# A change to a kernel

A Trainium2 kernel in raw Bass. Each change is traced through the code before it is run; then its result is given, and at the end why.

## The inputs

From the reference program:

~~~python
D_MODEL = 1024
BATCH = 1
SEQ = 256
DEPTH = 2
ROPE_THETA = 10000.0
NORM_EPS = 1e-6
QBLK = 128
NEG = -1e30
A_HEADS = 6
A_HEAD_DIM = 64
A_CONFIGS = ((128, 1), (512, 4), (2048, 16))
B_HEADS = 6
B_NOPE = 64
B_ROPE = 32
B_V = 64
B_Q_LORA = 384
B_KV_LORA = 128
C_HEADS = 4
C_QK = 32
C_V = 2 * C_QK
C_SUBLN_EPS = 1e-5
A_WIDTH = A_HEADS * A_HEAD_DIM
B_WIDTH = B_HEADS * B_V
C_WIDTH = C_HEADS * C_V
MIX_WIDTH = A_WIDTH + B_WIDTH + C_WIDTH
IN_SPLITS = (A_WIDTH, A_WIDTH, A_WIDTH,
             B_Q_LORA, B_KV_LORA, B_ROPE,
             C_HEADS * 2 * C_QK, C_HEADS * 2 * C_QK, C_WIDTH)
IN_COLS = int(sum(IN_SPLITS))
D_FF = 4 * D_MODEL
DEPTH_2 = 4
N_MIXERS = 3
N_RET = len(range(0, DEPTH_2, N_MIXERS))
N_CF = len(range(1, DEPTH_2, N_MIXERS))
N_SC = len(range(2, DEPTH_2, N_MIXERS))
RET_HEADS = 4
RET_DK = D_MODEL // RET_HEADS
RET_VDIM = 2 * D_MODEL
RET_DV = RET_VDIM // RET_HEADS
RET_CHUNK = 128
RET_IN = 2 * D_MODEL + 2 * RET_VDIM
ROPE_BASE = 10000.0
def setup_inputs(seed=0):
    out = dict(first_inputs(seed))
    for name, value in second_inputs(seed + 1).items():
        if name != "x":
            out[name + "_2"] = value
    return out
def setup_inputs(seed=0):
    import zlib
    import numpy as np
    out = dict(_drawn_inputs(seed))
    spreads = {}
    factors = {'mla_q_norm_g': 7.759,
     'mla_kv_norm_g': 3.167,
     'cf_b_pw1_2': 6.71,
     'cf_b_dw_2': 3.241,
     'cf_ln_b_2': 7.594,
     'cf_b_pw2_2': 4.181}
    for name, (base, spread) in spreads.items():
        noise = np.random.default_rng([zlib.crc32(name.encode()), seed]).standard_normal(out[name].shape)
        drawn = base * np.exp(spread * noise) if base else spread * noise
        out[name] = jnp.asarray(drawn.astype(out[name].dtype))
    for name, factor in factors.items():
        out[name] = (out[name] * factor).astype(out[name].dtype)
    return out
~~~

## The kernel

This version passes the check below. Parts that the changes do not touch are left out, as marked.

~~~python
from contextlib import ExitStack
import math
import concourse.bass as bass
from concourse import mybir
F32 = mybir.dt.float32
F32R = mybir.dt.float32r
I32 = mybir.dt.int32
ALU = mybir.AluOpType
ACT = mybir.ActivationFunctionType
AX = mybir.AxisListType
P = 128
D = 1024
S = 256
NT = S // P
KC = D // P
# ... lines 16 to 30 left out
UQ, UKV, MID_TILE, LATE_TILE, OUT_TILE = 6, 7, 8, 10, 12
# ... lines 32 to 40 left out
AHEAD = 3
VEC_CHUNK = 3
TW = 2048
# ... lines 44 to 70 left out
ALL = "attn mlp1 mlpf mlp2 ret cf sc"
MLP = "mlp1 mlpf mlp2"
POST = "mlp2 ret cf sc"
class Section:
    def __init__(self, index):
        self.kind, self.layer = SECTIONS[index]
        self.index = index
        self.tile0 = sum(TILES[k] for k, _ in SECTIONS[:index])
        self.tiles = TILES[self.kind]
    def slot(self, c):
        return (self.tile0 + c) % RING
    def fill(self, c, i=0):
        return i + (self.tile0 + c) // RING
class Stage:
    def __init__(self, sem, incs):
        self.sem = sem
        self.base = [sum(incs.get(k, 0) for k, _ in SECTIONS[:i]) for i in range(len(SECTIONS) + 1)]
    def at(self, sec, n):
        v = n + self.base[sec.index]
        return max(v, 0) if isinstance(v, int) else v
class Chain:
    def __init__(self, eng, sem):
        self.eng, self.sem, self.n = eng, sem, 0
# ... lines 94 to 100 left out
def build(nc, a, out):
    ctx = ExitStack()
    with ctx:
# ... lines 104 to 122 left out
        row = sb("row", [P, D])
# ... lines 124 to 129 left out
        ps = ctx.enter_context(nc.psum_tensor("ps", [P, 8, 512], F32))
# ... lines 131 to 139 left out
        tmp, tmp2 = region(15360, 1024), region(0, 1024)
# ... lines 141 to 179 left out
        cbias = region(7680, D)
        chh = region(8704, NT, D)
# ... lines 182 to 186 left out
        ss, ms, rstd, r2 = st[:, 0:2], st[:, 2:4], st[:, 4:6], st[:, 6:8]
# ... lines 188 to 201 left out
        used = [sem(f"used{i}") for i in range(RING)]
        x_half = Stage(sem("x_half"), times(4, ALL))
        xf_half = Stage(sem("xf_half"), times(4, "mlpf"))
        fin_ss = Stage(sem("fin_ss"), times(2, "mlpf"))
        fin_rs = Stage(sem("fin_rs"), times(2, "mlpf"))
        ss_ready = Stage(sem("ss_ready"), times(2, ALL))
        rstd_ready = Stage(sem("rstd_ready"), times(2, "attn ret cf sc"))
        r2_ready = Stage(sem("r2_ready"), times(1, MLP))
        scale_rows = Stage(sem("scale_rows"), times(1, "cf sc"))
        scale_sb = Stage(sem("scale_sb"), times(1, "cf sc"))
# ... lines 212 to 215 left out
        wu_ready = Stage(sem("wu_ready"), times(1, MLP + " cf sc"))
        wu_sb = Stage(sem("wu_sb"), times(2, "cf sc"))
        uT_ready = Stage(sem("uT_ready"), times(2, MLP + " cf sc"))
        evac_a = Stage(sem("evac_a"), {"attn": 6, "ret": 8})
        evac_v = Stage(sem("evac_v"), {"attn": 6, "ret": 4})
        feed_T = Stage(sem("feed_T"), {"attn": 1, "ret": 8, "cf": 8})
        feed_hi = Stage(sem("feed_hi"), {**times(16, MLP), "attn": 7, "ret": 8, "cf": 8, "sc": 4})
        feed_lo = Stage(sem("feed_lo"), {**times(16, MLP), "attn": 7, "ret": 8, "cf": 8, "sc": 4})
        row_in = Stage(sem("row_in"), times(16, POST + " mlpf"))
        acc_ready = Stage(sem("acc_ready"), times(3, ALL))
        post_sq = Stage(sem("post_sq"), times(4, POST))
# ... lines 227 to 241 left out
        rope_done = Stage(sem("rope_done"), {"ret": 2 * RH})
# ... lines 243 to 261 left out
        qk_low = Stage(sem("qk_low"), {"ret": 2 * RH})
        qk_sum = Stage(sem("qk_sum"), {"ret": 2 * RH})
        cs_scaled = Stage(sem("cs_scaled"), {"ret": 1})
        cs_turned = Stage(sem("cs_turned"), {"ret": 1})
        cs_sb = Stage(sem("cs_sb"), {"ret": 1})
        decay_in = Stage(sem("decay_in"), {"ret": 16})
        ret_scores = Stage(sem("ret_scores"), {"ret": RH})
        ret_decayed = Stage(sem("ret_decayed"), {"ret": RH})
        ret_pv = Stage(sem("ret_pv"), {"ret": RH})
        gn_var = Stage(sem("gn_var"), {"ret": RH, "cf": 2})
        gn_rs = Stage(sem("gn_rs"), {"ret": RH, "cf": 2})
        gn_shift = Stage(sem("gn_shift"), {"ret": RH, "cf": 2})
        y_normed = Stage(sem("y_normed"), {"ret": RH, "cf": 2})
        y_gated = Stage(sem("y_gated"), {"ret": RH})
# ... lines 276 to 280 left out
        conv_e = Stage(sem("conv_e"), {"cf": KC + 2})
        conv_a = Stage(sem("conv_a"), {"cf": KC + 2})
# ... lines 283 to 287 left out
        hh_ready = Stage(sem("hh_ready"), {"cf": 4})
        gates_sb = Stage(sem("gates_sb"), {"sc": 8})
        z_done = Stage(sem("z_done"), {"sc": 4})
        y_ready = Stage(sem("y_ready"), {"sc": 4})
# ... lines 292 to 392 left out
        def tiles_of(sec):
            l = sec.layer
            if sec.kind in ("mlp1", "mlpf", "mlp2"):
                first = sec.kind != "mlp2"
# ... lines 397 to 436 left out
            elif sec.kind == "sc":
# ... lines 438 to 451 left out
        def _(sp):
            def load(sec, c, view):
                slot = sec.slot(c)
                sp.wait_ge(lo_ready[slot], sec.fill(c))
# ... lines 456 to 473 left out
            last = sections[-1]
            for t in range(NT):
                for h in range(2):
                    c = slice(h * 512, (h + 1) * 512)
                    sp.wait_ge(x_half.sem, x_half.at(last, 2 * t + h + 1))
# ... lines 479 to 481 left out
        def _(pe):
            def tile_ready(sec, c):
                slot = sec.slot(c)
                pe.wait_ge(lo_ready[slot], sec.fill(c) + 1)
# ... lines 486 to 493 left out
            def feed_x(prev, sec, t):
                if t == 1 and sec.index > 0:
                    pe.wait_ge(xT_lo.sem, xT_lo.at(sec, KC))
                for h in range(2):
                    if prev is not None:
                        pe.wait_ge(x_half.sem, x_half.at(prev, 2 * t + h + 1))
                    for c in range(4 * h, 4 * h + 4):
# ... lines 501 to 508 stand in the diff
                return three(ps[:, bank, off:off + n], xT_h[:, kc, t * P:(t + 1) * P], xT_l[:, kc, t * P:(t + 1) * P],
                             w_hi[:, slot, wsl], w_lo[:, slot, wsl], start, stop)
            def very_first_group(sec):
                for h in range(2):
                    for t in range(NT):
                        for kl in range(4):
                            if h == 0 and kl == 0:
                                pe.wait_ge(first_lo, 1)
                            elif h == 1 or kl == 2:
                                tile_ready(sec, h)
                            ins = wide_part(sec, h, t, 4 * h + kl, 512, slice(kl * 512, (kl + 1) * 512), t, 0,
                                            h == 0 and kl == 0, h == 1 and kl == 3)
                    ins.then_inc(used[sec.slot(h)], 1)
            def first_group(prev, sec):
                if sec.index == 0:
                    very_first_group(sec)
                    return
                for t in range(NT):
# ... lines 527 to 540 stand in the diff
                    n, cols = 256 * (w1 - w0), slice(kc * 256, (kc + 1) * 256)
                    return three(ps[:, t, off:off + n].rearrange("p (j n) -> p j n", n=256), xT_h[:, kc, t * P:(t + 1) * P], xT_l[:, kc, t * P:(t + 1) * P],
                                 w_hi[:, w0:w1, cols], w_lo[:, w0:w1, cols], kc == 0, stop)
# ... lines 544 to 550 stand in the diff
                            part(t, kc, b, b + 1, 256, True).then_inc(used[b], 1)
                        else:
# ... lines 553 to 560 stand in the diff
                    ins = pe.transpose(ps[:, 3, t * P:(t + 1) * P], rstd[:, t:t + 1].to_broadcast([P, P]), ident[:])
                ins.then_inc(scale_rows.sem, 1)
            def turn_ups(sec, t, src, ready):
                ready()
                for j in range(2):
                    for c in range(2):
                        at = (2 * j + c) * P
# ... lines 568 to 570 left out
            def wide(sec, c, n, h, bank0):
                slot = tile_ready(sec, c)
                for kl in range(4):
                    kc = 4 * h + kl
                    for t in range(NT):
                        wsl = slice(kl * n, kl * n + n)
                        ins = three(ps[:, bank0 + t, 0:n], xT_h[:, kc, t * P:(t + 1) * P], xT_l[:, kc, t * P:(t + 1) * P],
                                    w_hi[:, slot, wsl], w_lo[:, slot, wsl], kc == 0, kc == KC - 1)
                ins.then_inc(used[slot], 1)
            def up(sec, bank, c, between=None):
                slot = tile_ready(sec, c)
                for f in range(2):
                    if f == 1 and between:
                        between()
                    for kc in range(KC):
                        wsl = slice(kc * 256 + f * P, kc * 256 + (f + 1) * P)
                        ins = three(ps[:, bank, f * S:(f + 1) * S], w_hi[:, slot, wsl], w_lo[:, slot, wsl],
                                    xT_h[:, kc, :], xT_l[:, kc, :], kc == 0, kc == KC - 1)
                ins.then_inc(used[slot], 1)
            def up_halves(sec, k, c, between=None):
                slot = tile_ready(sec, c)
                for f in range(2):
# ... lines 593 to 595 left out
                    for kc in range(KC):
                        wsl = slice(kc * 256 + f * P, kc * 256 + (f + 1) * P)
                        both = xT[:, kc, :, :].rearrange("p a b -> p (a b)")
                        if kc == 0:
                            pe.matmul(ps[:, bank, :], w_hi[:, slot, wsl], both, start=True, stop=False)
                        pe.matmul(ps[:, bank, 0:S], w_lo[:, slot, wsl], xT_h[:, kc, :], start=False, stop=False)
                        if kc > 0:
                            ins = pe.matmul(ps[:, bank, :], w_hi[:, slot, wsl], both, start=False, stop=kc == KC - 1)
# ... lines 604 to 612 left out
            def down(sec, k, c, first=False):
                pe.wait_ge(feed_lo.sem, feed_lo.at(sec, k + 1))
                slot = tile_ready(sec, c)
                for cc in range(2):
                    for t in range(NT):
                        for h in range(2):
                            ins = down_part(slot, k % 2, cc, t, h, first and cc == 0, False)
                ins.then_inc(used[slot], 1)
            def last_downs(sec, k, c, then, late=False):
                if late:
                    parts = [(0, 0, 0), (0, 0, 1), (0, 1, 0), (1, 0, 0), (1, 0, 1), (1, 1, 0), (0, 1, 1), (1, 1, 1)]
                else:
                    parts = [(i, t, h) for t in range(NT) for h in range(2) for i in range(2)]
                for i, t, h in parts:
                    if t == 0 and h == 0:
                        pe.wait_ge(feed_lo.sem, feed_lo.at(sec, k + i + 1))
# ... lines 629 to 634 stand in the diff
                        if i == 0:
# ... lines 636 to 642 stand in the diff
                        ins = pe.transpose(ps[:, 4 + k % 2, c * S + t * P:c * S + (t + 1) * P],
                                           src[:, t, (2 * at + c) * P:(2 * at + c + 1) * P], ident[:])
                ins.then_inc(feed_T.sem, 1)
            def mlp(prev, sec, then):
                first_ups(prev, sec)
                turn_ups(sec, 0, usq, lambda: pe.wait_ge(sq_done.sem, sq_done.at(sec, 1)))
                up_halves(sec, 2, 2, lambda: turn_ups(sec, 1, usq, lambda: pe.wait_ge(sq_done.sem, sq_done.at(sec, 2))))
                down(sec, 0, 3, first=True)
# ... lines 651 to 657 left out
                last_downs(sec, STEPS - 2, 30, then)
            def attn(prev, sec, then):
                first_group(prev, sec)
                def turn_rows():
                    pe.wait_ge(rows_in, 16 * len(row_loads))
                    for c in range(KC):
# ... lines 664 to 795 left out
                def late_chunk(i):
                    for kc in (2 * (i % 4), 2 * (i % 4) + 1):
                        c, first = LATE_TILE + kc // 4, kc % 4 * 512 + 256 * (i // 4)
# ... lines 799 to 873 left out
                for h in range(2):
                    late_out(1, 1, 0, h, True).then_inc(acc_ready.sem, 1)
                for h in range(2):
# ... lines 877 to 883 left out
                    if h == 0:
                        ins.then_inc(acc_ready.sem, 1)
# ... lines 886 to 888 left out
            def ret(prev, sec, then):
# ... lines 890 to 972 left out
            def cf(prev, sec, then):
# ... lines 974 to 1029 left out
                def out_half(t, k):
                    slot = tile_ready(sec, 8 + k)
                    pe.wait_ge(feed_lo.sem, feed_lo.at(sec, 4 * t + k + 1))
                    if t == 1 and k == 3:
                        then(False)
                    for cc in range(2):
                        lh, ll = half_step(u_h, k)[:, cc, :], half_step(u_l, k)[:, cc, :]
                        for h in range(2):
# ... lines 1038 to 1040 left out
                            if k == 3 and cc == 1 and not (t == 1 and h == 1):
                                ins.then_inc(acc_ready.sem, 1)
                    if t == 1:
                        ins.then_inc(used[slot], 1)
                    elif k < 3:
# ... lines 1046 to 1052 left out
                pe.wait_ge(conv_a.sem, conv_a.at(sec, conv_at(7, 1)))
                back_late(1)
                out_half(0, 1)
                out_half(0, 2)
                pe.wait_ge(y_normed.sem, y_normed.at(sec, 2))
                for k in range(4):
                    turn_half(1, k)
# ... lines 1060 to 1066 stand in the diff
                        m = 3 * j + q
                        if m >= 4:
                            jj, qq = divmod(m - 4, 3)
                            if qq == 2:
                                pe.wait_ge(z_done.sem, z_done.at(sec, jj + 1))
                            else:
                                pe.wait_ge(gates_sb.sem, gates_sb.at(sec, 2 * jj + qq + 1))
# ... lines 1074 to 1080 left out
                down(sec, 0, SC_OUT[0], first=True)
# ... lines 1082 to 1084 left out
                last_downs(sec, 2, SC_OUT[2], then, True)
            pe.wait_ge(ident_in, 16)
            pe.wait_ge(first_g_in, 16)
            pe.transpose(ps[:, 0, 0:KC], tmp[0:KC, 0:P], ident[0:KC, 0:KC]).then_inc(first_T, 1)
            for t in range(NT):
                pe.wait_ge(x_in[t], 16)
                feed_x(None, sections[0], t)
            for _ in range(5):
                pe.matmul(ps[:, 1, 0:P], ident[:], ident[:], start=True, stop=True)
            for prev, sec in pairs:
# ... lines 1095 to 1101 stand in the diff
        def _(act):
            def prepare(sec, c):
                if sec.tile0 + c + AHEAD >= N_TILES:
                    return
                slot, fill = sec.slot(c + AHEAD), sec.fill(c + AHEAD)
                act.wait_ge(raw_in[slot], fill * 16 + 16)
                act.wait_ge(used[slot], fill)
                act.activation(w_hi[:, slot, :], w_raw[:, slot, :], ACT.Copy).then_inc(hi_ready[slot], 1)
            def prepare_first():
                act.wait_ge(raw_in[0], 16)
                act.activation(w_hi[:, 0, 0:TW // 2], w_raw[:, 0, 0:TW // 2], ACT.Copy).then_inc(first_hi, 1)
                act.activation(w_hi[:, 0, TW // 2:TW], w_raw[:, 0, TW // 2:TW], ACT.Copy).then_inc(hi_ready[0], 1)
            def prepare_half(sec, c, i):
                if sec.tile0 + c + AHEAD >= N_TILES:
                    return
                slot, fill, part = sec.slot(c + AHEAD), sec.fill(c + AHEAD), slice(i * TW // 2, (i + 1) * TW // 2)
                if i == 0:
                    act.wait_ge(raw_in[slot], fill * 16 + 16)
                    act.wait_ge(used[slot], fill)
                    act.activation(w_hi[:, slot, part], w_raw[:, slot, part], ACT.Copy)
                else:
                    act.activation(w_hi[:, slot, part], w_raw[:, slot, part], ACT.Copy).then_inc(hi_ready[slot], 1)
            def load_row(sec):
                i = sec.layer
                src = (a["final_g"].rearrange("(a n) -> a n", a=1) if sec.kind == "mlpf"
                       else a["norm_g_2"][i, 3:4] if sec.kind == "mlp2" else a["norm_g_2"][i, 1:2])
                act.dma_start(row[:], src.to_broadcast([P, D])).then_inc(row_in.sem, 16)
            def sum_added(prev, t):
                if prev.kind in POST.split():
                    for h in range(2):
                        b = 2 * t + h
                        act.wait_ge(post_sq.sem, post_sq.at(prev, b - 1))
                        if prev.kind == "cf":
                            act.wait_ge(hh_ready.sem, hh_ready.at(prev, b + 1))
                            src = chh[:, t, h * 512:(h + 1) * 512]
                        elif b < 3:
                            act.wait_ge(acc_ready.sem, acc_ready.at(prev, b + 1))
                            src = ps[:, b, :]
                        else:
                            act.wait_ge(used[prev.slot(prev.tiles - 1)], prev.fill(prev.tiles - 1) + 1)
                            src = ps[:, b, :]
                        scale = r2[:, t:t + 1] if prev.kind == "mlp2" else 1.0
                        act.activation(two(junk)[:, h, :], src, ACT.Square, scale=scale, accum_out=pss[:, b:b + 1]).then_inc(post_sq.sem, 1)
                if prev.kind == "mlpf":
                    act.wait_ge(xf_half.sem, xf_half.at(prev, 2 * t + 2))
                    act.activation(junk, x[:, t, :], ACT.Square, accum_out=fss[:, t:t + 1]).then_inc(fin_ss.sem, 1)
            def sum_x(prev, sec, t):
                if prev is not None:
                    act.wait_ge(x_half.sem, x_half.at(prev, 2 * t + 2))
                act.wait_ge(ss_ready.sem, ss_ready.at(sec, t))
                act.activation(junk, x[:, t, :], ACT.Square, accum_out=ss[:, t:t + 1]).then_inc(ss_ready.sem, 1)
            def feed_x(sec, t):
                for c in range(KC):
                    if c % 2 == 0:
                        act.wait_ge(xT_ready.sem, xT_ready.at(sec, 4 * t + (2 * (c // 4) + 2 if sec.index == 0 and t == 1 else c // 2 + 1)))
                    act.activation(xT_h[:, c, t * P:(t + 1) * P], xT_bank(sec, c, t), ACT.Copy,
                                   scale=norm_gain(sec, c)).then_inc(xT_hi.sem, 1)
            def begin(prev, sec):
                for t in range(NT):
                    if prev is not None and not (prev.kind == "cf" and t == 0):
                        sum_added(prev, t)
                    if sec is None:
                        continue
                    if t == 1 and sec.kind in ("cf", "sc"):
                        act.wait_ge(post_sq.sem, post_sq.at(prev, 4))
# ... lines 1167 to 1184 left out
                if sec.kind not in ("attn", "mlp1"):
                    if prev is not None:
                        act.wait_ge(x_half.sem, x_half.at(prev, 4))
                    load_row(sec)
            def mlp(prev, sec):
                begin(prev, sec)
                for t in range(NT):
                    if t == 0:
                        act.wait_ge(wu_ready.sem, wu_ready.at(sec, 1))
                    else:
                        act.wait_ge(used[sec.slot(1)], sec.fill(1) + 1)
# ... lines 1196 to 1203 left out
                for k in range(2, STEPS):
                    act.wait_ge(used[sec.slot(2 * k - 2)], sec.fill(2 * k - 2) + 1)
# ... lines 1206 to 1210 left out
                    act.wait_ge(used[sec.slot(2 * k - 1)], sec.fill(2 * k - 1) + 1)
# ... lines 1212 to 1214 left out
            def evac(sec, g, n=512):
                tile = 2 * g + 3 if sec.kind == "attn" and g >= 3 else 2 * g + 1
                act.wait_ge(used[sec.slot(tile)], sec.fill(tile) + 1)
# ... lines 1218 to 1234 left out
            def attn(prev, sec):
# ... lines 1236 to 1261 left out
                for t in range(NT):
                    if t == 0:
                        act.wait_ge(uq_ready.sem, uq_ready.at(sec, 1))
                    else:
                        act.wait_ge(used[sec.slot(UQ)], sec.fill(UQ) + 1)
# ... lines 1267 to 1278 left out
                for s in range(STAGES):
# ... lines 1280 to 1302 left out
                    if m is not None and m >= C_MAPS and m % 2:
                        i = pv_of(set_of(m))
                        act.wait_ge(pv_ready.sem, pv_ready.at(sec, i + 1))
                        if i == CH + 5:
                            act.wait_ge(used[sec.slot(OUT_TILE)], sec.fill(OUT_TILE) + 1)
                        act.activation(pair_out(i)[0], ps[:, 7, 0:S], ACT.Copy).then_inc(feed_hi.sem, 1)
                    if s == 12:
                        act.wait_ge(pv_sb.sem, pv_sb.at(sec, CH))
                        act.activation(tmp[:, 0:512], mixed.rearrange("p t n -> p (t n)"), ACT.Square).then_inc(sub_sq.sem, 1)
# ... lines 1312 to 1316 left out
                    if s == 15:
                        act.wait_ge(used[sec.slot(LATE_TILE + 1)], sec.fill(LATE_TILE + 1) + 1)
# ... lines 1319 to 1326 left out
            def ret(prev, sec):
# ... lines 1328 to 1347 left out
                for n in range(2 * RH):
                    act.wait_ge(used[sec.slot(8 + n)], sec.fill(8 + n) + 1)
# ... lines 1350 to 1364 left out
                def high(k):
                    act.wait_ge(feed_T.sem, feed_T.at(sec, k + 1))
                    if k >= 2:
                        act.wait_ge(used[sec.slot(24 + k - 2)], sec.fill(24 + k - 2) + 1)
# ... lines 1369 to 1383 left out
            def cf(prev, sec):
# ... lines 1385 to 1388 left out
                for t in range(NT):
                    if t == 0:
                        act.wait_ge(wu_ready.sem, wu_ready.at(sec, 1))
                    else:
                        act.wait_ge(used[sec.slot(1)], sec.fill(1) + 1)
# ... lines 1394 to 1435 left out
                def high(t, k):
# ... lines 1437 to 1448 left out
                    elif t == 1:
                        act.wait_ge(acc_ready.sem, acc_ready.at(sec, 2))
# ... lines 1451 to 1457 left out
                act.dma_start(cbias, a["cf_b_pw2_2"].to_broadcast([P, D])).then_inc(bias_in.sem, 16)
# ... lines 1459 to 1467 left out
            def sc(prev, sec):
                def high(k):
                    act.wait_ge(y_ready.sem, y_ready.at(sec, k + 1))
                    if k >= 2:
                        act.wait_ge(used[sec.slot(SC_OUT[k - 2])], sec.fill(SC_OUT[k - 2]) + 1)
                    act.activation(u_h[:, k % 2, :, :], sy[:, k % 2, :, :], ACT.Copy).then_inc(feed_hi.sem, 1)
                begin(prev, sec)
                for t in range(NT):
                    if t == 0:
                        act.wait_ge(wu_ready.sem, wu_ready.at(sec, 1))
                    else:
                        act.wait_ge(used[sec.slot(1)], sec.fill(1) + 1)
# ... lines 1480 to 1486 left out
                for n in range(15):
# ... lines 1488 to 1493 left out
                    if q < 2:
                        if n < 2:
                            act.wait_ge(uT_ready.sem, uT_ready.at(sec, n + 1))
                        else:
                            act.wait_ge(used[sec.slot(n)], sec.fill(n) + 1)
# ... lines 1499 to 1509 left out
            act.dma_start(tmp[0:KC, 0:P], a["ln1_g"][0].rearrange("(c p) -> c p", p=P)).then_inc(first_g_in, 16)
# ... lines 1511 to 1526 left out
        def _(pool):
# ... lines 1528 to 1543 left out
            def mlp(sec):
# ... lines 1545 to 1553 left out
                half = KC * TAP_SETS // 2
# ... lines 1555 to 1561 left out
            def attn(sec):
                pool.wait_ge(lat_ss.sem, lat_ss.at(sec, 1))
                step.link(pool.tensor_scalar(lms[:, 0:2], lss[:, 0:2], 1.0 / BQ, EPS, ALU.mult, ALU.add))
                step.link(pool.tensor_scalar(lms[:, 2:4], lss[:, 2:4], 1.0 / BKV, EPS, ALU.mult, ALU.add))
# ... lines 1566 to 1576 left out
            def ret(sec):
# ... lines 1578 to 1586 left out
            for prev, sec in pairs:
                begin(prev, sec)
                dict(attn=attn, mlp1=mlp, mlpf=mlp, mlp2=mlp, ret=ret, cf=cf, sc=mlp)[sec.kind](sec)
            begin(sections[-1], None)
        @block.vector
        def _(vec):
            step = Chain(vec, vec_step)
            tt, ts, stt = vec.tensor_tensor, vec.tensor_scalar, vec.scalar_tensor_tensor
            def prepare(sec, c):
                if sec.tile0 + c + AHEAD < N_TILES:
                    slot = sec.slot(c + AHEAD)
                    vec.wait_ge(hi_ready[slot], sec.fill(c + AHEAD) + 1)
                    tt(w_lo[:, slot, :], w_raw[:, slot, :], w_hi[:, slot, :].bitcast(F32), ALU.subtract).then_inc(lo_ready[slot], 1)
            def prepare_first():
                vec.wait_ge(first_hi, 1)
                tt(w_lo[:, 0, 0:TW // 2], w_raw[:, 0, 0:TW // 2], w_hi[:, 0, 0:TW // 2].bitcast(F32), ALU.subtract).then_inc(first_lo, 1)
                vec.wait_ge(hi_ready[0], 1)
                tt(w_lo[:, 0, TW // 2:TW], w_raw[:, 0, TW // 2:TW], w_hi[:, 0, TW // 2:TW].bitcast(F32), ALU.subtract).then_inc(lo_ready[0], 1)
            def prepare_half(sec, c, i):
                if sec.tile0 + c + AHEAD < N_TILES:
                    slot, part = sec.slot(c + AHEAD), slice(i * TW // 2, (i + 1) * TW // 2)
                    if i == 0:
                        vec.wait_ge(hi_ready[slot], sec.fill(c + AHEAD) + 1)
                        tt(w_lo[:, slot, part], w_raw[:, slot, part], w_hi[:, slot, part].bitcast(F32), ALU.subtract)
                    else:
                        tt(w_lo[:, slot, part], w_raw[:, slot, part], w_hi[:, slot, part].bitcast(F32), ALU.subtract).then_inc(lo_ready[slot], 1)
            def post_scale(prev, t):
                vec.wait_ge(post_sq.sem, post_sq.at(prev, 2 * t + 2))
                step.link(ts(pms[:, t:t + 1], pss[:, 2 * t:2 * t + 1], pss[:, 2 * t + 1:2 * t + 2], 1.0 / D, ALU.add, ALU.mult))
                ts(pms[:, t:t + 1], pms[:, t:t + 1], EPS, None, ALU.add).then_inc(post_sum.sem, 1)
# ... lines 1617 to 1645 stand in the diff
                if prev.kind in POST.split():
# ... lines 1647 to 1677 stand in the diff
                def low(k):
                    vec.wait_ge(feed_hi.sem, feed_hi.at(sec, k + 1))
                    src = ps[:, 4 + k, :] if k < 2 else sq[:, k % 2, :]
                    tt(u_l[:, k % 2, :, :].rearrange("p a b -> p (a b)"), src,
                       u_h[:, k % 2, :, :].rearrange("p a b -> p (a b)").bitcast(F32), ALU.subtract).then_inc(feed_lo.sem, 1)
                begin(prev, sec)
                for t in range(NT):
                    vec.wait_ge(relu_done.sem, relu_done.at(sec, t + 1))
                    stt(usq[:, t, :], ps[:, t, :], 0.0, relu[:, t, :], ALU.max, ALU.mult).then_inc(sq_done.sem, 1)
# ... lines 1687 to 1692 left out
                step.link(ts(ms, ss, 1.0 / D, EPS, ALU.mult, ALU.add))
                vec.reciprocal(r2, ms).then_inc(r2_ready.sem, 1)
# ... lines 1695 to 1702 left out
                for k in range(2, STEPS):
                    vec.wait_ge(low_sb.sem, low_sb.at(sec, k - 1))
                    tt(two(uadd[:, k % 2, :]), ps[:, up_bank(k):up_bank(k) + 2, 0:S], two(ulow[:, k % 2, :]), ALU.add).then_inc(sum_done.sem, 1)
                    vec.wait_ge(sum_done.sem, sum_done.at(sec, k - 1))
                    vec.wait_ge(feed_lo.sem, feed_lo.at(sec, k - 1))
                    stt(sq[:, k % 2, :], uadd[:, k % 2, :], 0.0, uadd[:, k % 2, :], ALU.max, ALU.mult).then_inc(sq_done.sem, 1)
# ... lines 1709 to 1716 left out
            def columns():
                vec.wait_ge(rowsT, 1)
                for c in range(KC):
# ... lines 1720 to 1723 left out
            def angles():
# ... lines 1725 to 1731 left out
                step.link(ts(s_n, s_ang, 1.0 / (2 * math.pi), magic, ALU.mult, ALU.add))
                step.link(ts(s_n, s_n, magic, None, ALU.subtract))
                src = s_ang
                for part in TWO_PI_PARTS:
                    step.link(stt(s_r, s_n, -part, src, ALU.mult, ALU.add))
                    src = s_r
                ts(s_r, s_r, -PI_BELOW, PI_BELOW, ALU.max, ALU.min).then_inc(angle_ready, 1)
            def cosines():
                vec.wait_ge(sin_ready, 1)
                step.link(stt(cs[:, :, 0, :], s_n, -2.0, s_n, ALU.mult, ALU.mult))
# ... lines 1742 to 1759 left out
            def attn(prev, sec):
                c64, s64 = [rope[:, t, 0:32] for t in range(NT)], [rope[:, t, 32:64] for t in range(NT)]
                c32, s32 = [rope[:, t, 64:80] for t in range(NT)], [rope[:, t, 80:96] for t in range(NT)]
                def evac(p, n=512):
                    tile = 2 * p + 3 if p >= 3 else 2 * p + 1
                    vec.wait_ge(used[sec.slot(tile)], sec.fill(tile) + 1)
# ... lines 1766 to 1811 left out
                for t in range(NT):
                    if t == 0:
                        vec.wait_ge(ukv_ready.sem, ukv_ready.at(sec, 1))
                    else:
                        vec.wait_ge(used[sec.slot(UKV)], sec.fill(UKV) + 1)
# ... lines 1817 to 1822 left out
                def normalise(m):
# ... lines 1824 to 1829 left out
                    for t in range(NT):
                        c = slice(0, P) if t == 0 else slice(P, P + S)
                        if second:
                            first = sm[:, slot_of(m), c]
# ... lines 1834 to 1847 left out
                def pair_low(m):
# ... lines 1849 to 1851 left out
                    tt(lo, ps[:, 7, 0:S], hi.bitcast(F32), ALU.subtract).then_inc(feed_lo.sem, 1)
                for s in range(STAGES):
# ... lines 1854 to 1856 left out
                    if s == 13:
                        vec.wait_ge(sub_sq.sem, sub_sq.at(sec, 1))
                        vec.tensor_reduce(sss, tmp[:, 0:512].rearrange("p (h d) -> p h d", d=CV), AX.X, ALU.add).then_inc(sub_ss.sem, 1)
# ... lines 1860 to 1889 left out
                    if s == 15:
                        vec.wait_ge(used[sec.slot(LATE_TILE + 1)], sec.fill(LATE_TILE + 1) + 1)
# ... lines 1892 to 1922 left out
            def ret(prev, sec):
                def evac(g):
                    vec.wait_ge(used[sec.slot(2 * g + 1)], sec.fill(2 * g + 1) + 1)
                    ts(rv[:, 1, 512 * g:512 * g + 512], ps[:, 2 * (g % 2) + 1, :], rstd[:, 1:2], None, ALU.mult).then_inc(evac_v.sem, 1)
                def turn_head(n):
# ... lines 1928 to 1930 left out
                    tt(qk_sums, ps[:, up_bank(n):up_bank(n) + 2, 0:S], qk_lows[:, n % 2, :, :], ALU.add).then_inc(qk_sum.sem, 1)
# ... lines 1932 to 1936 left out
                    tt(rqkT[:, c + 1, :], qk_sin[:, 0, :], qk_cos[:, 1, :], ALU.add).then_inc(rope_done.sem, 1)
                def decay(h):
# ... lines 1939 to 1941 left out
                    tt(rST[:, h, :], ps[:, h, 0:384], rD[:, h, :], ALU.mult).then_inc(ret_decayed.sem, 1)
# ... lines 1943 to 1950 left out
                def shift(h):
                    vec.wait_ge(gn_rs.sem, gn_rs.at(sec, h + 1))
                    j = 2 * h
                    stt(gshift[:, j:j + 2], mv[:, j:j + 2, 0], -1.0, grs[:, j:j + 2], ALU.mult, ALU.mult).then_inc(gn_shift.sem, 1)
                def gate(h):
# ... lines 1956 to 1958 left out
                    tt(v, v, rg[:, :, h * RDV:(h + 1) * RDV], ALU.mult).then_inc(y_gated.sem, 1)
# ... lines 1960 to 2011 left out
            def cf(prev, sec):
# ... lines 2013 to 2017 left out
                def glu(j):
# ... lines 2019 to 2022 left out
                    else:
                        vec.wait_ge(scale_sb.sem, scale_sb.at(sec, 1))
                        vec.wait_ge(used[sec.slot(2 * j + 1)], sec.fill(2 * j + 1) + 1)
                        tt(csg[:, j % 2, :, :], ps[:, 4 + (2 * j + 1) % 4, :].rearrange("p (c n) -> p c n", c=2), both, ALU.mult).then_inc(gate_scaled.sem, 1)
# ... lines 2027 to 2070 left out
                def shift(t):
                    vec.wait_ge(gn_rs.sem, gn_rs.at(sec, t + 1))
                    stt(gshift[:, t:t + 1], mv[:, t:t + 1, 0], -1.0, grs[:, t:t + 1], ALU.mult, ALU.mult).then_inc(gn_shift.sem, 1)
                def low(t, k):
                    vec.wait_ge(feed_hi.sem, feed_hi.at(sec, 4 * t + k + 1))
                    tt(half_step(u_l, k), half_step(csl, k), half_step(u_h, k).bitcast(F32), ALU.subtract).then_inc(feed_lo.sem, 1)
# ... lines 2077 to 2094 left out
            def sc(prev, sec):
                def low(k):
                    vec.wait_ge(feed_hi.sem, feed_hi.at(sec, k + 1))
                    tt(u_l[:, k % 2, :, :], sy[:, k % 2, :, :], u_h[:, k % 2, :, :].bitcast(F32), ALU.subtract).then_inc(feed_lo.sem, 1)
# ... lines 2099 to 2103 left out
                for j in range(4):
# ... lines 2105 to 2115 left out
                    vec.wait_ge(used[sec.slot(h)], sec.fill(h) + 1)
# ... lines 2117 to 2130 left out
                    tt(sy[:, j % 2, :, :], scv[:, :, :], sgb[:, j % 2, :, :], ALU.mult).then_inc(y_ready.sem, 1)
# ... lines 2132 to 2139 left out
            vec.tensor_copy(first_g[:], ps[:, 0, 0:KC]).then_inc(first_ready, 1)
# ... lines 2141 to 2186 left out
~~~

## The check

Each version is built for the chip and then run in the instruction-level simulator with its race detector on. The run must end, and the outputs must be finite and agree with the reference within bounds. A version can fail by a data race, a semaphore race, a deadlock, NaN or inf, wrong values, a read of memory that it has not written, or a refusal by the build. The simulator fills memory that was never written with NaN and refuses most reads of bytes that still belong to an earlier tile. The race detector takes semaphore waits and drains, with what follows from them, as order. Queue order serves between TensorE's matmuls and transposes, except in the row-tile case below; on another engine it does not order a compute instruction's write after an earlier compute instruction's read, whatever the distance. It also counts as data races, when nothing orders them, two engines on one PSUM bank and 32-partition quadrant, reads included; two matmuls from different row tiles of one tiling mode into one bank and quadrant; and two Pool instructions in which different Q7 cores both read or both write the same 16 partitions, the cores being counted from each operand's start partition. A wait on an engine's compute instruction covers its earlier compute instructions. Most reads of SBUF or PSUM bytes last written under another tensor's name are refused, padding included.

## Change 1, to the kernel above

~~~diff
--- before.py
+++ after.py
@@ -501,8 +501,6 @@
                         ins = pe.transpose(xT_bank(sec, c, t), x[:, t, c * P:(c + 1) * P], ident[:])
                         if c % 2:
                             ins.then_inc(xT_ready.sem, 1)
-            def slow_feed(prev, sec):
-                return prev is not None and prev.kind == "mlpf"
             def wide_part(sec, c, t, kc, n, wsl, bank, off, start, stop):
                 slot = sec.slot(c)
                 pe.wait_ge(xT_lo.sem, xT_lo.at(sec, 8 * t + kc + 1))
@@ -527,14 +525,12 @@
                     for h in range(2):
                         tile_ready(sec, h)
                         for kl in range(4):
-                            if t == 0 and h == 1 and kl == 2 and prev is not None and not slow_feed(prev, sec):
+                            if t == 0 and h == 1 and kl == (3 if prev.kind == "mlpf" else 2):
                                 feed_x(prev, sec, 1)
                             ins = wide_part(sec, h, t, 4 * h + kl, 512, slice(kl * 512, (kl + 1) * 512), t, 0,
                                             h == 0 and kl == 0, h == 1 and kl == 3)
                         if t == 1:
                             ins.then_inc(used[sec.slot(h)], 1)
-                    if t == 0 and slow_feed(prev, sec):
-                        feed_x(prev, sec, 1)
             def first_ups(prev, sec):
                 a, b = tile_ready(sec, 0), tile_ready(sec, 1)
                 def part(t, kc, w0, w1, off, stop):
@@ -544,7 +540,7 @@
                 for t in range(NT):
                     for kc in range(KC):
                         pe.wait_ge(xT_lo.sem, xT_lo.at(sec, 8 * t + kc + 1))
-                        if t == 0 and kc == 6 and not slow_feed(prev, sec):
+                        if t == 0 and kc == (7 if prev.kind == "cf" else 6):
                             feed_x(prev, sec, 1)
                         if t == 1 and kc == KC - 1:
                             part(t, kc, a, a + 1, 0, False).then_inc(used[a], 1)
@@ -553,8 +549,6 @@
                             ins = part(t, kc, a, b + 1, 0, kc == KC - 1)
                     if t == 0:
                         ins.then_inc(wu_ready.sem, 1)
-                        if slow_feed(prev, sec):
-                            feed_x(prev, sec, 1)
             def turn_scales(sec):
                 pe.wait_ge(rstd_ready.sem, rstd_ready.at(sec, 2))
                 for t in range(NT):
@@ -629,6 +623,8 @@
                         tile_ready(sec, c + i)
                     slot = sec.slot(c + i)
                     down_part(slot, (k + i) % 2, 0, t, h, False, False)
+                    if t == 1 and h == 1 and i == 1:
+                        then(True)
                     ins = down_part(slot, (k + i) % 2, 1, t, h, False, i == 1)
                     if t == 1 and h == 1:
                         ins.then_inc(used[slot], 1)
@@ -636,7 +632,6 @@
                             then(False)
                     elif i == 1:
                         ins.then_inc(acc_ready.sem, 1)
-                then(True)
             def turn_step(sec, k, src, at):
                 for c in range(2):
                     for t in range(NT):
@@ -1060,7 +1055,6 @@
                 out_half(0, 3)
                 for k in range(4):
                     out_half(1, k)
-                then(True)
             def sc(prev, sec, then):
                 def ups(j, q0=0):
                     for q in range(q0, 3):
@@ -1095,7 +1089,7 @@
                 def then(done):
                     if sec.index + 1 < len(sections):
                         after = sections[sec.index + 1]
-                        if done == slow_feed(sec, after):
+                        if done == (sec.kind == "mlpf"):
                             feed_x(sec, after, 0)
                 dict(attn=attn, mlp1=mlp, mlpf=mlp, mlp2=mlp, ret=ret, cf=cf, sc=sc)[sec.kind](prev, sec, then)
         @block.scalar
@@ -1617,29 +1611,34 @@
             def add(prev, t):
                 if t == 0 and prev.kind in POST.split() + ["mlpf"]:
                     vec.wait_ge(row_in.sem, row_in.at(prev, 16))
+                ins = None
+                for h in range(2):
+                    ins = sum_half(prev, t, h)
+                finish(prev, t, ins)
+            def sum_half(prev, t, h):
+                part, b, c = (tmp, tmp2)[t], 2 * t + h, slice(h * 512, (h + 1) * 512)
+                if prev.kind in ("mlp2", "ret", "sc"):
+                    if h == 0:
+                        vec.wait_ge(post_sq.sem, post_sq.at(prev, 2 * t + 1))
+                    else:
+                        post_scale(prev, t)
+                if b < 3:
+                    vec.wait_ge(acc_ready.sem, acc_ready.at(prev, b + 1))
+                else:
+                    vec.wait_ge(used[prev.slot(prev.tiles - 1)], prev.fill(prev.tiles - 1) + 1)
+                if prev.kind == "attn":
+                    return tt(x[:, t, c], ps[:, b, :], x[:, t, c], ALU.add).then_inc(x_half.sem, 1)
+                if prev.kind == "mlp1":
+                    return stt(x[:, t, c], ps[:, b, :], r2[:, t:t + 1], x[:, t, c], ALU.mult, ALU.add).then_inc(x_half.sem, 1)
+                if prev.kind == "mlpf":
+                    return stt(x[:, t, c], ps[:, b, :], r2[:, t:t + 1], x[:, t, c], ALU.mult, ALU.add).then_inc(xf_half.sem, 1)
+                if prev.kind == "cf":
+                    return tt(chh[:, t, c], ps[:, b, :], cbias[:, c], ALU.add).then_inc(hh_ready.sem, 1)
+                if prev.kind == "mlp2":
+                    return stt(part[:, c], ps[:, b, :], r2[:, t:t + 1], row[:, c], ALU.mult, ALU.mult)
+                return tt(part[:, c], ps[:, b, :], row[:, c], ALU.mult)
+            def finish(prev, t, ins, sec=None):
                 part = (tmp, tmp2)[t]
-                if prev.kind in ("mlp2", "ret", "sc"):
-                    vec.wait_ge(post_sq.sem, post_sq.at(prev, 2 * t + 1))
-                for h in range(2):
-                    b, c = 2 * t + h, slice(h * 512, (h + 1) * 512)
-                    if h == 1 and prev.kind in ("mlp2", "ret", "sc"):
-                        post_scale(prev, t)
-                    if b < 3:
-                        vec.wait_ge(acc_ready.sem, acc_ready.at(prev, b + 1))
-                    else:
-                        vec.wait_ge(used[prev.slot(prev.tiles - 1)], prev.fill(prev.tiles - 1) + 1)
-                    if prev.kind == "attn":
-                        tt(x[:, t, c], ps[:, b, :], x[:, t, c], ALU.add).then_inc(x_half.sem, 1)
-                    elif prev.kind == "mlp1":
-                        stt(x[:, t, c], ps[:, b, :], r2[:, t:t + 1], x[:, t, c], ALU.mult, ALU.add).then_inc(x_half.sem, 1)
-                    elif prev.kind == "mlpf":
-                        stt(x[:, t, c], ps[:, b, :], r2[:, t:t + 1], x[:, t, c], ALU.mult, ALU.add).then_inc(xf_half.sem, 1)
-                    elif prev.kind == "cf":
-                        tt(chh[:, t, c], ps[:, b, :], cbias[:, c], ALU.add).then_inc(hh_ready.sem, 1)
-                    elif prev.kind == "mlp2":
-                        ins = stt(part[:, c], ps[:, b, :], r2[:, t:t + 1], row[:, c], ALU.mult, ALU.mult)
-                    else:
-                        ins = tt(part[:, c], ps[:, b, :], row[:, c], ALU.mult)
                 if prev.kind == "cf":
                     vec.wait_ge(hh_ready.sem, hh_ready.at(prev, 2 * t + 2))
                     ins = tt(part, chh[:, t, :], row[:], ALU.mult)
@@ -1647,31 +1646,51 @@
                     step.link(ins)
                     if prev.kind == "cf":
                         post_scale(prev, t)
+                    if sec is not None:
+                        feed_x(sec, 0, 5, 7)
                     vec.wait_ge(post_rs.sem, post_rs.at(prev, t + 1))
                     for h in range(2):
                         c = slice(h * 512, (h + 1) * 512)
                         stt(x[:, t, c], part[:, c], prs[:, t:t + 1], x[:, t, c], ALU.mult, ALU.add).then_inc(x_half.sem, 1)
+                        if sec is not None and h == 0:
+                            feed_x(sec, 0, 7, 8)
                 if prev.kind == "mlpf":
                     vec.wait_ge(xf_half.sem, xf_half.at(prev, 2 * t + 2))
                     vec.wait_ge(fin_rs.sem, fin_rs.at(prev, t + 1))
                     for h in range(2):
                         c = slice(h * 512, (h + 1) * 512)
                         stt(x[:, t, c], x[:, t, c], frs[:, t:t + 1], row[:, c], ALU.mult, ALU.mult).then_inc(x_half.sem, 1)
-            def feed_x(sec, t):
-                for c in range(KC):
-                    if c % 2 == 0:
+            def feed_x(sec, t, first=0, last=KC):
+                for c in range(first, last):
+                    if c % 2 == 0 or c == first:
                         vec.wait_ge(xT_hi.sem, xT_hi.at(sec, 8 * t + (c // 4 * 4 + 4 if sec.index == 0 and t == 1 else c + 2)))
                     stt(xT_l[:, c, t * P:(t + 1) * P], xT_bank(sec, c, t), norm_gain(sec, c),
                         xT_h[:, c, t * P:(t + 1) * P].bitcast(F32), ALU.mult, ALU.subtract).then_inc(xT_lo.sem, 1)
             def begin(prev, sec):
-                for t in range(NT):
-                    if prev is not None and not (prev.kind == "cf" and t == 0):
-                        add(prev, t)
-                    if sec is None:
-                        continue
-                    feed_x(sec, t)
-                    if prev is None and t == 0:
-                        prepare_first()
+                if prev is not None and prev.kind == "cf":
+                    feed_x(sec, 0, 0, 5)
+                    ins = None
+                    for h in range(2):
+                        ins = sum_half(prev, 1, h)
+                    finish(prev, 1, ins, sec)
+                    feed_x(sec, 1)
+                elif prev is not None and prev.kind == "mlpf":
+                    add(prev, 0)
+                    sum_half(prev, 1, 0)
+                    feed_x(sec, 0, 0, 4)
+                    ins = sum_half(prev, 1, 1)
+                    feed_x(sec, 0, 4, 8)
+                    finish(prev, 1, ins)
+                    feed_x(sec, 1)
+                else:
+                    for t in range(NT):
+                        if prev is not None:
+                            add(prev, t)
+                        if sec is None:
+                            continue
+                        feed_x(sec, t)
+                        if prev is None and t == 0:
+                            prepare_first()
                 if sec is not None and prev is not None:
                     prepare(sec, -1)
             def mlp(prev, sec):
~~~

### Trace

1. The diff, hunk by hunk.
 - PE: `slow_feed` is removed.
 - PE `first_group`: the transposes of row block 1 move to h=1, before kl=3 when the previous section is `mlpf`, else before kl=2.
 - PE `first_ups`: they move to kc=7 after `cf`, else stay at kc=6. The slow branch goes.
 - PE `last_downs`: `then(True)` moves from the end to just before the last `down_part`.
 - PE `cf`: the closing `then(True)` is removed.
 - PE `then`: the test becomes `done == (sec.kind == "mlpf")`.
 - Vector: `add` is split into `sum_half` and `finish`. `finish` may call `feed_x(sec, 0, 5, 7)` and `feed_x(sec, 0, 7, 8)`.
 - Vector `feed_x`: it gains `first`/`last`, and its wait is taken at even c or at `c == first`.
 - Vector `begin`: separate orders for `cf` and `mlpf`.
 - Touched, among others: `ps` banks 0 to 3 and the `xT_bank` banks, `xT_l`, `x`, `chh`, `tmp`/`tmp2`; semaphores `xT_hi`, `xT_lo`, `xT_ready`, `x_half`, `xf_half`, `acc_ready`, `used`, `post_sq`, `hh_ready`.

2. `then` and the removed calls. The old condition was `done == slow_feed(sec, after)`, and `slow_feed` tested its first argument for kind `mlpf`. The new test is the same for a non-None `sec`. Does removing the last `then(True)` of `cf` lose a feed? For `cf` the test is `True == False`, so that call did nothing. `out_half(1, 3)` still calls `then(False)`, which issues the t=0 transposes. That closes the removal.

3. `last_downs` for `mlpf`, `late=False`. The parts run (i,t,h) = (0,0,0),(1,0,0),(0,0,1),(1,0,1),(0,1,0),(1,1,0),(0,1,1),(1,1,1). `then(True)` fires inside the last one. It waits for `x_half` 1 and 2 of `mlpf`. Can they arrive while the final matmul is still held back? The vector engine's `add(prev, 0)` needs `acc_ready` 1 and 2, incremented after parts (1,0,0) and (1,0,1), both earlier on the queue. It then needs `xf_half` 2 and `fin_rs` 1; ACT's `sum_added(prev, 0)` waits only for `xf_half` 2 to give `fin_ss`. The lines between `fin_ss` and `fin_rs` are left out, but nothing printed there depends on the last matmul. No cycle is visible.

4. Vector `begin` after `mlpf`. `sum_half(prev, 1, 0)` has b=2 and waits for `acc_ready` 3, given by part (1,1,0). `feed_x(sec, 0, 0, 4)` waits for `xT_hi` 2 at c=0 and 4 at c=2; the PE transposes that ACT needs come before the last matmul. `sum_half(prev, 1, 1)` has b=3 and waits for `used` of the last tile, which the last matmul raises after those transposes. `feed_x(sec, 0, 4, 8)` waits for 6 and 8. `finish(prev, 1, ins)` then gives `x_half` 3 and 4.
 On PE, `first_group` runs t=0 up to kc=6 with `xT_lo` 7. At h=1, kl=3 it enters `feed_x(prev, sec, 1)`, which waits for `xT_lo` 8, already on its way before `finish`. This order closes.

5. Banks in that handover. `first_group` writes bank 0 for t=0 after `xT_lo` 1, and the vector engine issues that increment after both `sum_half(prev, 0, h)` reads; their results are waited on through `xf_half` 2 in `finish`. Bank 1 is written later still. Banks 2 and 3, which the vector engine reads for t=1, are not written by `first_group`. No bank conflict shows. The body of `xT_bank` is left out.

6. `sum_half` itself for the other kinds. `mlp2`, `ret`, `sc`: at h=0 it waits for `post_sq` 2t+1, at h=1 it runs `post_scale`, as before. `add` passes the last `ins` to `finish`, and `step.link(ins)` covers it. `attn` and `mlp1` pass an unused `ins`. `cf` overwrites `ins` in `finish` after waiting for `hh_ready` 2t+2. Operands and engines are those of the old lines, so the split by itself changes nothing.

7. `cf` into the following `mlp2`: the vector sequence. `feed_x(sec, 0, 0, 5)`, two `sum_half(prev, 1, h)`, then `finish(prev, 1, ins, sec)`: `step.link`, `post_scale`, `feed_x(sec, 0, 5, 7)`, wait `post_rs` 2, `stt` to `x` half 0 (`x_half` 3), `feed_x(sec, 0, 7, 8)`, `stt` to half 1 (`x_half` 4), then `feed_x(sec, 1)`. `cf` is in `POST`, and `sec` is not None because a `cf` section is not the last, so every one of these calls runs.

8. The wait counts in these calls. The line is `vec.wait_ge(xT_hi.sem, xT_hi.at(sec, 8 * t + (... else c + 2)))`, with `sec.index` above 0. At t=0:
 - c=0: 2; c=2: 4; c=4: 6. These are even entries.
 - c=5 as `first`: 7; c=6: 8. Both are within the eight increments of t=0.
 - c=7 as `first` of `feed_x(sec, 0, 7, 8)`: 0 + 7 + 2 = 9.
 Formerly the wait was taken at even c only, so the largest value at t=0 was 8. The new `c == first` clause applies the c+2 formula to an odd c, which overshoots by one.

9. Who can supply `xT_hi` 9? ACT's `feed_x` increments `xT_hi` once per c, eight for t=0. The ninth is c=0 of t=1, which first waits for `xT_ready.at(sec, 4 * 1 + 0 + 1)` = 5. PE increments `xT_ready` once per odd c, four for t=0, so the fifth follows the c=1 transpose of PE `feed_x(prev, sec, 1)`. That routine begins with `pe.wait_ge(xT_lo.sem, xT_lo.at(sec, KC))`, i.e. `xT_lo` 8.
 `xT_lo` 8 is the increment of the vector instruction for c=7, t=0, which is behind the wait for 9. In addition, `first_ups` at kc=7 waits for `xT_lo` 8 before it reaches `feed_x`.

10. Could another path break the ring? `x_half` 3 is already issued and does not help, since PE stops at `xT_lo` first. The vector queue is in order, so `feed_x(sec, 1)` cannot run ahead. The Trainium skill gives each engine its own instruction stream with semaphores as the only link, and all three streams (vector on `xT_hi` 9, ACT on `xT_ready` 5, PE on `xT_lo` 8) are fixed by printed lines. ACT's `begin` is partly left out, but its `feed_x` is unchanged, and the totals agree with the old maximum of 8 at t=0. The cycle holds on every schedule.

11. Weighing. The `mlpf` handover, met earlier, shows no fault in order or banks. The `cf` handover stops for certain: the vector engine waits for a ninth `xT_hi` that needs its own eighth `xT_lo`. The forecast is a hang when the `mlp2` after `cf` begins, before any output is complete.

Verdict before the run: it deadlocks (chance of passing: 3 in 100).

### Result

The version deadlocked.

~~~text
DeadlockException: Deadlock detected!
simulate(): machine quiescent with 37 timeline(s) still parked — deadlock:
  core 0 I-13778: parked on SemWait { wait: SyncWait { sync_type: semaphore, id: 126, ant_name: Some("xT_ready"), wait_mode: sem_ge_imm, wait_value: Some(61), wait_reg: None }, receive_overhead_ns: 8 }
  core 0 I-14980: parked on SemWait { wait: SyncWait { sync_type: semaphore, id: 140, ant_name: Some("post_sum"), wait_mode: sem_ge_imm, wait_value: Some(7), wait_reg: None }, receive_overhead_ns: 35 }
[cut]
~~~

## Trying a fix

Steps 8 to 10 found it: `xT_ready` 61, likely 56 + 5, is step 9's fifth count; `post_sum` 7 likely awaits later work, and the cut hides `xT_hi`. Waits at even c already cover c=5 and c=7, so only the odd-entry clause must go.

~~~diff
--- before.py
+++ after.py
@@ -1663,5 +1663,5 @@
             def feed_x(sec, t, first=0, last=KC):
                 for c in range(first, last):
-                    if c % 2 == 0 or c == first:
+                    if c % 2 == 0:
                         vec.wait_ge(xT_hi.sem, xT_hi.at(sec, 8 * t + (c // 4 * 4 + 4 if sec.index == 0 and t == 1 else c + 2)))
                     stt(xT_l[:, c, t * P:(t + 1) * P], xT_bank(sec, c, t), norm_gain(sec, c),
~~~

The call ending at c=4 waits for `xT_hi` 6, which covers c=5; c=6 waits for 8, which covers c=7. `xT_lo` 8 then no longer needs the ninth `xT_hi`, so PE can enter row block 1. Queue order keeps the earlier waits in force. A hidden bank or ordering fault in the new `cf` handover remains possible, because `xT_bank` and parts of ACT's `begin` are left out, but the printed order closes. Chance of passing: 91 in 100.

The patched version passed the check.

The pass confirms that the ring is gone and that the new handovers run through under this check; the patched version was not run on a chip. The patch cures the fault, adds no order, and gives up no part of the change but the surplus clause. "only the odd-entry clause must go" is too strong: rounding an odd entry's count down to its pair's would serve too. The try's "likely" readings rest on left-out lines. No hunk of change 1 was tested alone.

## Why change 1 failed

The deciding rule is the code's own semaphore arithmetic: a wait may not ask for a count whose supply depends on the waiting engine's own later signal. Before the change, one loop over all c waited at even c only, so each odd c stood behind its pair's wait. The Trainium skill's architecture page says engines synchronize only through semaphores, so a chip would hang too (not run).

The trace in hindsight. The right cause was found, and steps 8 and 9 decided it. The message supports step 10, whose account of ACT rested on partly left-out lines. Step 7's claim that a `cf` section is not the last rested on the left-out section list. The `mlpf` handover of steps 3 to 5, with the lines before `fin_rs` and the body of `xT_bank` left out, raised no fault, and the patched version keeps it and passes.

To carry over. When a loop that waits once per pair is split into ranges, compute the wait value at every new entry index, odd ones included, and compare it with the increments that can arrive before that engine's own next signal.
